# A change to a kernel

A Trainium2 kernel in Tile. Each change is traced through the code before it is run; then its result is given, and at the end why.

## The inputs

From the reference program:

~~~python
D_MODEL = 1024
BATCH = 1
SEQ = 512
DEPTH = 2
GRID_W = 64
CTX_LEN = 256
HEAD_DIM = 64
ROPE_BASE = 10000.0
NORM_EPS = 1e-6
NEG_INF = -1e30
Q_BLOCK = 128
DIFF_HEADS = 4
DIFF_WIDTH = DIFF_HEADS * 2 * HEAD_DIM
NA_HEADS = 8
NA_WIDTH = NA_HEADS * HEAD_DIM
NA_MAX_ROWS = 8
NA_COLS = 16
AB_Q_COLS = DIFF_WIDTH + NA_WIDTH
AB_IN = 3 * DIFF_WIDTH + 3 * NA_WIDTH
AB_OUT = DIFF_WIDTH + NA_WIDTH
GQA_HEADS = 16
GQA_KV_HEADS = 4
GQA_GROUP = GQA_HEADS // GQA_KV_HEADS
SWA_WINDOW = 128
C_Q_COLS = GQA_HEADS * HEAD_DIM
C_KV_COLS = GQA_KV_HEADS * HEAD_DIM
C_IN = C_Q_COLS + 2 * C_KV_COLS
FFN_HIDDEN = (8 * D_MODEL + 3 * 256 - 1) // (3 * 256) * 256
N_EVEN = (DEPTH + 1) // 2
N_ODD = DEPTH // 2
kernel_name = "hybrid_diffattn_natten_swa_prefix_trunk"
_drawn_inputs = setup_inputs
def setup_inputs(seed: int = 0) -> dict:
    key = jax.random.key(seed)
    ks = jax.random.split(key, 19)
    nrm = lambda k, shape, std: jax.random.normal(k, shape, jnp.float32) * std
    D = D_MODEL
    return {
        'x': nrm(ks[0], (BATCH, SEQ, D), 1.0),
        'c': nrm(ks[1], (BATCH, D), 1.0),
        'ctx': nrm(ks[2], (BATCH, CTX_LEN, D), 1.0),
        'c_ctx': nrm(ks[3], (D,), 1.0),
        'ada_w': nrm(ks[4], (DEPTH, D, 6 * D), 0.5 * D ** -0.5),
        'ada_b': nrm(ks[5], (DEPTH, 6 * D), 0.02),
        'norm_g': 1.0 + nrm(ks[6], (DEPTH, 2, D), 0.01),
        'w_in_ab': nrm(ks[7], (N_EVEN, D, AB_IN), D ** -0.5),
        'w_out_ab': nrm(ks[8], (N_EVEN, AB_OUT, D), AB_OUT ** -0.5),
        'diff_lambda': nrm(ks[9], (N_EVEN, 4, HEAD_DIM), 0.1),
        'diff_sub_g': 1.0 + nrm(ks[10], (N_EVEN, 2 * HEAD_DIM), 0.01),
        'na_rpb': nrm(ks[11], (N_EVEN, NA_HEADS, 2 * NA_MAX_ROWS - 1, 2 * NA_COLS - 1), 0.1),
        'w_in_c': nrm(ks[12], (N_ODD, D, C_IN), D ** -0.5),
        'w_out_c': nrm(ks[13], (N_ODD, C_Q_COLS, D), C_Q_COLS ** -0.5),
        'attn_sinks': nrm(ks[14], (N_ODD, GQA_HEADS), 0.5),
        'ffn_w1': nrm(ks[15], (DEPTH, D, FFN_HIDDEN), D ** -0.5),
        'ffn_w3': nrm(ks[16], (DEPTH, D, FFN_HIDDEN), D ** -0.5),
        'ffn_w2': nrm(ks[17], (DEPTH, FFN_HIDDEN, D), FFN_HIDDEN ** -0.5),
        'final_g': 1.0 + nrm(ks[18], (D,), 0.01),
    }
def setup_inputs(seed=0):
    import zlib
    import numpy as np
    out = dict(_drawn_inputs(seed))
    spreads = {}
    factors = {'norm_g': 8.0,
     'diff_lambda': 8.0,
     'diff_sub_g': 21.95,
     'na_rpb': 8.0,
     'attn_sinks': 8.0,
     'final_g': 32.686}
    for name, (base, spread) in spreads.items():
        noise = np.random.default_rng([zlib.crc32(name.encode()), seed]).standard_normal(out[name].shape)
        drawn = base * np.exp(spread * noise) if base else spread * noise
        out[name] = jnp.asarray(drawn.astype(out[name].dtype))
    for name, factor in factors.items():
        out[name] = (out[name] * factor).astype(out[name].dtype)
    return out
~~~

## The kernel

This version passes the check below. Parts that the changes do not touch are left out, as marked.

~~~python
from contextlib import ExitStack, nullcontext
import concourse.bass as bass
import concourse.tile as tile
from concourse import mybir
from concourse._compat import with_exitstack
from concourse.masks import make_identity
F32 = mybir.dt.float32
F32R = mybir.dt.float32r
AF = mybir.ActivationFunctionType
ALU = mybir.AluOpType
AX = mybir.AxisListType
PSUM = bass.MemoryType.PSUM
P = 128
D = 1024
KT = D // P
NX = 512
NC = 256
NT = NX + NC
# ... lines 19 to 26 left out
def f32(ap):
    return ap.bitcast(F32)
@with_exitstack
def tile_trunk(
    ctx: ExitStack,
    tc: tile.TileContext,
    xT: bass.AP,
    ctxT: bass.AP,
    cT: bass.AP,
    crow: bass.AP,
    ada_w: bass.AP,
    ada_wT0: bass.AP,
    ada_wT: bass.AP,
    ada_b: bass.AP,
    norm_g: bass.AP,
    final_g: bass.AP,
    sub_g: bass.AP,
    lam4: bass.AP,
    sinks: bass.AP,
    na_bias: bass.AP,
    rope: bass.AP,
    gmask: bass.AP,
    w_ab: bass.AP,
    wo_ab: bass.AP,
    w_c: bass.AP,
    wo_c: bass.AP,
    w1: bass.AP,
    w3: bass.AP,
    w2: bass.AP,
    out: bass.AP,
):
    nc = tc.nc
    const = ctx.enter_context(tc.tile_pool(name="const", bufs=1, reuse_waits="tile"))
    wpool = ctx.enter_context(tc.tile_pool(name="wpool", bufs=3, reuse_waits="tile"))
# ... lines 61 to 68 stand in the diff
    cr = [c2[k // 2][:, NC * (k % 2) : NC * (k % 2) + NC] for k in range(KT)]
    for k in range(KT):
        nc.sync.dma_start(xr[k], xT[:, k, :])
    ident = const.tile([P, P], F32, name="ident")
    make_identity(nc, ident)
    ones = const.tile([P, P], F32, name="ones")
    nc.vector.memset(ones, 1.0)
# ... lines 76 to 82 stand in the diff
    fg = const.tile([P, KT], F32, name="fg")
    sg8 = const.tile([P, 1], F32, name="sg8")
# ... lines 85 to 95 stand in the diff
        def __init__(self):
            self.items, self.raws, self.loaded, self.at = [], [], [], 0
            self.pools = {}
            self.small = set()
        def add(self, src, kind="w", eng=None):
            self.items.append((src, kind, eng or nc.vector))
        def add_made(self, srcs, fn, small=False):
            self.items.append((srcs, "made", fn))
            if small:
                self.small.add(len(self.items) - 1)
        def load(self, src):
            raw = self.pools["raw"]().tile([P, 1024], F32, tag="raw", name="raw")
            nc.sync.dma_start(raw if len(src.shape) == 2 else raw.rearrange("p (a n) -> p a n", a=src.shape[1]), src)
            return raw
        def request(self, upto):
            while len(self.raws) < min(upto, len(self.items)):
                src, kind, _ = self.items[len(self.raws)]
                if kind == "made":
                    self.raws.append([self.load(z) for z in src])
                    continue
                pool, tag = (self.pools["ada"], "ada") if kind == "ada" and self.pools.get("ada") else (wpool, "raw")
                raw = pool.tile([P, 1024], F32, tag=tag, name="raw")
                nc.sync.dma_start(raw, src)
                self.raws.append(raw)
        def make(self, upto):
            self.request(upto)
            while len(self.loaded) < min(upto, len(self.items)):
                raw, (_, kind, eng) = self.raws[len(self.loaded)], self.items[len(self.loaded)]
                if kind == "made":
                    self.loaded.append(eng(raw))
                    continue
# ... lines 127 to 143 left out
        def next(self, ahead=2, more=0):
            self.make(self.at + 1 + ahead)
            self.request(len(self.loaded) + more if more else min(self.at + 4, len(self.loaded) + 3))
            self.at += 1
            return self.loaded[self.at - 1]
        def part_tiles(self):
            pool = self.pools["parts"]()
            return [pool.tile([P, 1024], F32R, tag=z, name=z) for z in ("wh", "wl")]
    class Turns:
        def __init__(self, *pools):
            self.pools = list(pools)
        def __call__(self):
            self.pools.append(self.pools.pop(0))
            return self.pools[-1]
    S = Stream()
    def split(hi, lo, src, scale=1.0):
        nc.scalar.activation(hi, src, AF.Copy, scale=scale)
        return nc.vector.tensor_sub(lo, src, f32(hi))
    def split_by_dma(hi, lo, src):
        nc.scalar.activation(lo, src, AF.Copy, scale=-1.0)
        nc.gpsimd.dma_start(f32(lo), src, accum_op=ALU.add)
        nc.scalar.copy(hi, src)
    def mm3(ps, wh, wl, xh, xl, n=KT):
# ... lines 167 to 171 left out
    def keep_busy(ps, n, after=None):
        for _ in range(n):
            if after:
                with tc.issue_after(after.ins):
                    nc.tensor.matmul(ps[:, 0:P], ident, ones, start=True, stop=True)
            else:
                nc.tensor.matmul(ps[:, 0:P], ident, ones, start=True, stop=True)
    before = [None]
    def wo_slices(t, i):
        return [(lambda k, v=z.rearrange("p (i k m) -> p i k m", i=2, m=P)[:, i]: v[:, k, :]) for z in t]
    def wslice(t, m=P):
        v = t.rearrange("p (k m) -> p k m", m=m)
        return lambda k: v[:, k, :]
    def ada_mm(ps, raw, k, first, last):
        for j in range(4):
            nc.tensor.matmul(
                ps[32 * j : 32 * j + 32, 0:256], csil[:, k, :], raw[:, j * 256 : (j + 1) * 256], start=first, stop=last
            )
    def ada_out(sb, psum, pieces):
        pt = psum()
        for hh in range(2):
            nc.tensor.transpose(pt[:, hh * P : (hh + 1) * P], sb[:, hh * P : (hh + 1) * P], ident)
        for hh in range(2):
            src = pt[:, hh * P : (hh + 1) * P].rearrange("p (j w) -> p w j", w=32)[:, 0:2, :]
            for j0, nj, l, s, k0 in pieces:
                dst = mod[l][:, s, :, k0 : k0 + 2 * nj].rearrange("p v (j h) -> p v j h", h=2)[:, :, :, hh]
                b = adab[:, l, s, k0 : k0 + 2 * nj].rearrange("p (j h) -> p h j", h=2)[:, hh : hh + 1, :]
                nc.vector.tensor_add(dst, src[:, :, j0 : j0 + nj], b.to_broadcast([P, 2, nj]))
        for j0, nj, l, s, k0 in pieces:
            ada_scale(l, s, slice(k0, k0 + 2 * nj))
    def ada_scale(l, s, ks):
        if s in (1, 4):
            nk = ks.stop - ks.start
            nc.vector.scalar_tensor_tensor(
                amod[l][:, s // 3, :, ks],
                mod[l][:, s, :, ks],
                1.0,
                ng[:, l, s // 3 : s // 3 + 1, ks].to_broadcast([P, 2, nk]),
                op0=ALU.add,
                op1=ALU.mult,
            )
    def ada_rows(l, s, k, cs, raw, junk):
        col = mod[l][:, s, :, k : k + 1]
        nc.vector.scalar_tensor_tensor(junk, raw, 1.0, cs[0], op0=ALU.mult, op1=ALU.mult, accum_out=col[:, 0])
        nc.vector.scalar_tensor_tensor(junk, raw, 1.0, cs[1], op0=ALU.mult, op1=ALU.mult, accum_out=col[:, 1])
        if k == KT - 1:
            nc.vector.tensor_add(mod[l][:, s], mod[l][:, s], adab[:, l, s : s + 1, :].to_broadcast([P, 2, KT]))
            ada_scale(l, s, slice(0, KT))
    class PoolMap:
        def __init__(self, **tags):
            self.tags = tags
        def tile(self, shape, dtype, tag, name, **kw):
            pool, t, bufs = self.tags[tag]
            return pool.tile(shape, dtype, tag=t, name=name, bufs=bufs)
    def act_tables(name, after):
# ... lines 227 to 237 stand in the diff
    h_made = []
    def rstd_of(ps, accs, dim, pool):
# ... lines 240 to 245 stand in the diff
        nc.scalar.activation(t, ps[:, 0:n], AF.Ln, bias=epst, scale=1.0 / dim)
        nc.vector.tensor_scalar(v, ps[:, 0:n], 1.0 / dim, EPS, op0=ALU.mult, op1=ALU.add)
        nc.scalar.activation(y, t, AF.Exp, scale=-0.5)
        nc.scalar.activation(t, y, AF.Square)
        nc.vector.scalar_tensor_tensor(t, t, -0.5, v, op0=ALU.mult, op1=ALU.mult)
        nc.vector.scalar_tensor_tensor(y, t, 1.5, y, op0=ALU.add, op1=ALU.mult)
        return y
    def sq_sum(xs, pool, apart=False):
        n = xs[0].shape[-1]
        accs = [pool.tile([P, n], F32, tag=f"ns_a{e}", name="ns_a") for e in range(2)]
        for k, xk in enumerate(xs):
            e = int(k in (1, 3, 5))
            if k < 2:
                nc.scalar.activation(accs[e], xk, AF.Square)
                continue
            sq = pool.tile([P, n], F32, tag="ns_s", name="ns_s", bufs=2)
            nc.scalar.activation(sq, xk, AF.Square)
            if apart and k == KT - 1:
                return accs + [sq]
            if e:
                nc.gpsimd.tensor_add(accs[e], accs[e], sq)
            else:
                nc.vector.tensor_add(accs[e], accs[e], sq)
        return accs
    hb = [hpool.tile([P, 2, NT], F32R, name=f"hb{k}") for k in range(KT)]
    hx, hc = [t[:, :, 0:NX] for t in hb], [t[:, :, NX:NT] for t in hb]
    def h_make(k, h, xk, r, l, i, v, pool):
        n = h.shape[-1]
        t = pool.tile([P, n], F32, tag="ns_h", name="ns_h", bufs=2)
        b = mod[l][:, 3 * i, v, k : k + 1]
        nc.vector.scalar_tensor_tensor(t, xk, amod[l][:, i, v, k : k + 1], r, op0=ALU.mult, op1=ALU.mult)
        act = nc.scalar.activation(h[:, 0, :], t, AF.Identity, bias=b, scale=1.0)
        h_made.append((act, nc.vector.scalar_tensor_tensor(h[:, 1, :], t, b, f32(h[:, 0, :]), op0=ALU.add, op1=ALU.subtract)))
        return act
    xh = lambda k: hx[k][:, 0, :]
    xl = lambda k: hx[k][:, 1, :]
    ch = lambda k: hc[k][:, 0, :]
    cl = lambda k: hc[k][:, 1, :]
    def evac_pair(dst, col, n, src, scale):
        c = slice(col, col + n)
        for j in range(2):
            a = slice(64 * j, 64 * j + 64)
            nc.scalar.activation(dst[a, j, c], src[a, :], AF.Copy, scale=scale)
        for j in range(2):
            a, o = slice(64 * j, 64 * j + 64), slice(64 - 64 * j, 128 - 64 * j)
            nc.vector.scalar_tensor_tensor(
                dst[o, j, c], src[a, :], scale, f32(dst[a, j, c]), op0=ALU.mult, op1=ALU.subtract
            )
# ... lines 294 to 297 left out
    def rope_of(ps, pool, t=None):
        if t is None:
            t = pool.tile([P, NX], F32, tag="rt", name="rt", bufs=2)
        u = pool.tile([P, NX], F32, tag="ru", name="ru", bufs=1)
        nc.vector.stream_shuffle(u, ps, mask=SWAP16)
        nc.vector.tensor_mul(t, ps, cost)
        nc.gpsimd.tensor_mul(u, u, sint)
        nc.gpsimd.tensor_add(t, t, u)
        return t
# ... lines 307 to 327 left out
    def swap_halves(dst, src):
        nc.sync.dma_start(f32(dst[0:64]), f32(src[64:128]))
        nc.sync.dma_start(f32(dst[64:128]), f32(src[0:64]))
    def v_group(ps, g, w):
        for j in range(2):
            tt = 2 * g + j
            for k in range(KT):
                wh, wl = w[k // 4][0](k % 4), w[k // 4][1](k % 4)
                src = hc[k] if tt < 2 else hx[k]
                c = (tt if tt < 2 else tt - 2) * P
                a, b = src[:, 0, c : c + P], src[:, 1, c : c + P]
                nc.tensor.matmul(ps[:, j, :], a, wh, start=(k == 0), stop=False)
                nc.tensor.matmul(ps[:, j, :], b, wh, start=False, stop=False)
                nc.tensor.matmul(ps[:, j, :], a, wl, start=False, stop=(k == KT - 1))
# ... lines 342 to 426 left out
                hi, lo = [small_parts[0].tile([P, 512], F32R, tag=t, name=t) for t in ("wh", "wl")]
# ... lines 428 to 454 left out
    def weights0():
# ... lines 456 to 477 left out
        for j in (8, 10):
            S.add_made([w_c[j]], lambda raw: behind(*g_made, raw[0]))
        S.add_made([w_c[11]], lambda raw: behind(*h_made[3 - KT], raw[0]))
# ... lines 481 to 484 left out
    ada1 = [(0, 5, k) for k in range(KT // 2, KT)] + [(1, z, k) for z in range(6) for k in range(KT)]
    ada1_load, ada_raw = list(range(len(ada1))), []
    def ada_request(pool):
        if ada1_load:
            raw = pool.tile([P, 1024], F32, tag="ada", name="raw")
            nc.sync.dma_start(raw, ada_wT[KT // 2 + ada1_load.pop(0)])
            ada_raw.append(raw)
    with ExitStack() as st:
        sps = st.enter_context(tc.tile_pool(name="a_s", bufs=2, space=PSUM, reuse_waits="tile"))
        lin = st.enter_context(tc.tile_pool(name="a_lin", bufs=2, space=PSUM, reuse_waits="tile"))
        tps = st.enter_context(tc.tile_pool(name="a_t", bufs=2, space=PSUM, reuse_waits="tile"))
        linp = lambda: lin.tile([P, NX], F32, tag="lin", name="lin")
        tp = lambda shape=(P, 512): tps.tile(list(shape), F32, tag="t", name="t")
        sp2 = lambda shape=(P, 1024): sps.tile(list(shape), F32, tag="s", name="s")
        def add_qk(u, between=lambda: None):
            S.add(w_ab[8 + u if u < 4 else 12 + u])
            between()
            S.add(w_ab[u])
        def add_v(u):
            b = 12 + 2 * u if u < 2 else 16 + 2 * u
            S.add(w_ab[b])
            S.add(w_ab[b + 1])
        def add_ada0(b):
# ... lines 508 to 592 stand in the diff
                "q": sp.tile([P, 2, NT + 64], F32R, tag="q", name="q"),
            }
            if u < 4:
                units[u]["k2"] = sp.tile([P, 2, NT], F32R, tag="k2", name="k2", bufs=1)
        def qk_x(u, key, ps):
            col = NC + 64 if key == "q" and u >= 4 else NC
            scale = -0.125 if key == "q" else 1.0
            if u < 4:
                rt.append(rt.pop(0))
                ps = rope_of(ps, rp, rt[0])
            (evac_pair if u < 4 else evac_whole)(units[u][key], col, NX, ps, scale)
        def qk_c(u, key, w):
            wh, wl = w
            ps = linp()
            dst = units[u][key]
            mm3(ps[:, 0:NC], wh, wl, ch, cl)
            (evac_pair if u < 4 else evac_whole)(dst, 0, NC, ps[:, 0:NC], -0.125 if key == "q" else 1.0)
            if u < 4 and key == "k":
# ... lines 611 to 616 stand in the diff
                if key == "k":
                    qk_tiles(u)
                d["w"] = [wslice(t) for t in S.next()]
                ps = linp()
                mm3(ps, *d["w"], xh, xl)
                qk_x(u, key, ps)
            return [lambda: x("k"), lambda: qk_c(u, "k", d["w"]), lambda: x("q"), lambda: qk_c(u, "q", d["w"])]
        def v_pieces(u):
            d = {}
            def f(g):
                if g == 0:
                    d["w"] = vload()
                    vunits[u] = sp.tile([P, 6, 256], F32, tag="v", name="v")
                ps = linp().rearrange("p (t c) -> p t c", t=2)
                v_group(ps, g, d["w"])
                nc.scalar.copy(vunits[u][:, 2 * g : 2 * g + 2, :], ps)
            return [lambda g=g: f(g) for g in range(3)]
        def heads_of(u):
            return [[units[u][z][64 * c : 64 * c + 64] for c in range(2)] for z in ("q", "k")]
        def softmax_ctx(u):
            s = sp2((P, 2, 2, 256))
            if u < 4:
                q, k1, k2 = (units[u][z] for z in ("q", "k", "k2"))
                for c in range(2):
                    for i in range(2):
                        nc.tensor.matmul(s[:, c, i, :], q[:, c, i * P : (i + 1) * P], k1[:, c, 0:256], start=True, stop=False)
                        nc.tensor.matmul(s[:, c, i, :], q[:, c, i * P : (i + 1) * P], k2[:, c, 0:256], start=False, stop=True)
# ... lines 644 to 665 left out
        def diff_steps(u):
            at = ap.tile([P, NT], F32, tag="at", name="at")
            vc = slice((u % 2) * P, (u % 2) * P + P)
            steps = []
            def x_step(i):
                d = {}
                def a():
                    q, k1, k2 = (units[u][z] for z in ("q", "k", "k2"))
# ... lines 674 to 716 left out
            def cb():
# ... lines 718 to 728 left out
                sq = ap.tile([P, NT], F32, tag="p", name="sn_q", bufs=5)
# ... lines 730 to 752 left out
        def na_steps(u):
            at = ap.tile([P, NT], F32, tag="at", name="at")
            hv = [slice(64 * (2 * (u % 2) + c), 64 * (2 * (u % 2) + c) + 64) for c in range(2)]
            steps = []
            def x_step(j):
# ... lines 758 to 763 left out
                def a():
                    qh, kh = heads_of(u)
                    ql = [lambda a, t=t: t[:, a, NC + P * j : NC + P * (j + 1)] for t in qh]
                    bias = nbs[j % 2]
# ... lines 768 to 829 left out
            def cb():
                v = vunits[u // 2]
                pts = pt_tile(2, 4).rearrange("p z (a b) c -> p z a (b c)", b=2)
                for c in range(2):
                    t = tp((P, 2, 256))
                    for k in range(2):
                        for i in range(2):
                            nc.tensor.transpose(t[:, k, i * P : (i + 1) * P], d["p"][c][:, i, k * P : (k + 1) * P], ident)
                    if c:
                        nc.vector.tensor_copy(pts[:, c], t)
                    else:
                        nc.scalar.copy(pts[:, c], t)
                o = tp()
                values(o, [(lambda c, k=k: v[:, k, hv[c]], lambda c, k=k: pts[:, c, k, :], slice(0, NC)) for k in range(2)])
                nc.scalar.copy(at[:, 0:NC], o[:, 0:256])
                put_at(u, at)
            steps.append((ca, cb))
            return steps
        rows = [(s_, k) for s_ in range(2, 6) for k in range(KT)]
        last_sum = []
        def row_pieces(n):
            def f(s_, k):
                if (s_, k) == (2, 0):
                    load_rows([tables, rbuf])
                junk = rp.tile([P, NX], F32, tag="ru", name="junk", bufs=1).bitcast(mybir.dt.bfloat16)
                raw = S.next()
                if s_ < 5:
                    return ada_rows(0, s_, k, [tables, rbuf], raw, junk)
                with tc.issue_after(last_sum[0].ins):
                    ada_rows(0, s_, k, [tables, rbuf], raw, junk)
            out_ = []
            for _ in range(n):
                s_, k = rows.pop(0)
# ... lines 863 to 879 stand in the diff
            for li, l in enumerate(lists):
                keyed += [((i + 0.5) / len(l), li, f) for i, f in enumerate(l)]
            return [f for _, _, f in sorted(keyed, key=lambda z: z[:2])]
        def prep(m):
            def f():
                if m < KT - 1:
                    raw = ap.tile([P, NT], F32, tag="p", name="ar", bufs=5)
                    nc.sync.dma_start(raw, aT_dram[m])
                    parts = [(0, COLS, NC)]
                else:
                    raw = att0[m]
                    parts = [(0, COLS - 8, NC + 64), (COLS - 8, COLS, NC)]
                for c0, c1, a in parts:
                    z = [hx[m][:, i, :].rearrange("p (r c) -> p r c", r=ROWS)[:, :, c0:c1] for i in range(2)]
                    src = raw[:, a : a + ROWS * (c1 - c0)].rearrange("p (c r) -> p r c", r=ROWS)
                    nc.scalar.copy(z[0], src)
                    nc.vector.tensor_sub(z[1], src, f32(z[0]))
                split(hc[m][:, 0, :], hc[m][:, 1, :], raw[:, 0:NC])
            return f
        def wo_chunk(m, w, which, k0):
            wh, wl = wo_slices(w, m % 2)
            ps = linp()
            if which == "x":
                mm3(ps, wh, wl, lambda k: xh(k0 + k), lambda k: xl(k0 + k), 4)
                res, n, v = xr[m], NX, 0
                if k0 == 0:
                    xr[m] = res_tile()
                    rows_ = lambda z, a: z.rearrange(f"p ({a}) -> p r c", r=ROWS)
                    nc.vector.scalar_tensor_tensor(
                        rows_(xr[m], "r c"), rows_(ps, "r c"), mod[0][:, 2, 0, m : m + 1], rows_(res, "c r"), op0=ALU.mult, op1=ALU.add
# ... lines 910 to 950 left out
        held = []
# ... lines 952 to 960 left out
        nmap = PoolMap(
            ns_a0=(ap, "at", 2), ns_a1=(ap, "at", 2), ns_s=(ap, "p", 5), ns_h=(ap, "p", 5),
            ns_v=(ap, "at", 2), ns_y=(ap, "at", 2), ns_t=(ap, "p", 5),
# ... lines 964 to 970 left out
        nmap = PoolMap(
            ns_a0=(sp, "k1", 2), ns_a1=(sp, "k1", 2), ns_s=(sp, "v", 2), ns_h=(sp, "q", 2),
            ns_v=(sp, "k1", 2), ns_y=(sp, "k2", 1), ns_t=(sp, "v", 2),
# ... lines 974 to 978 left out
    with ExitStack() as st:
        H = NT // 2
        fp = st.enter_context(tc.tile_pool(name="f_work", bufs=1, reuse_waits="tile"))
        small_parts.append(st.enter_context(tc.tile_pool(name="f_parts", bufs=1, reuse_waits="tile")))
        spool0.append(res_tile())
        apool = st.enter_context(tc.tile_pool(name="f_ada", bufs=2, reuse_waits="tile"))
# ... lines 985 to 990 left out
        fpp = Turns(*[st.enter_context(tc.tile_pool(name=f"f_ps{i}", bufs=1, space=PSUM, reuse_waits="tile")) for i in range(8)])
# ... lines 992 to 999 left out
        class Carve:
            def __init__(self, places):
                sq = [2, 3]
                self.places = places
                self.tags = dict(ns_a0=[0], ns_a1=[1], ns_s=sq, ns_h=sq, ns_v=[4], ns_y=[5], ns_t=[0])
            def tile(self, shape, dtype, tag, name, **kw):
                turn = self.tags[tag]
                turn.append(turn.pop(0))
                return self.places[turn[-1]]
# ... lines 1009 to 1017 left out
            t = [apool.tile([P, 1024], F32, tag="ada", name="norm") for _ in range(2)] + [csr[1]]
# ... lines 1019 to 1083 left out
        def seven(c, u, first=lambda: None, late=False):
            def product(name, part):
                ps = fps()[:, 0:H]
                wh, wl = (wslice(z) for z in part)
# ... lines 1088 to 1097 left out
            p1, p2 = item("b11", "b21")
# ... lines 1099 to 1143 left out
        def down_last(js):
            w = [S.next(3 - i, 1) for i in range(4)]
            part = lambda i, m: [z[:, m * P : (m + 1) * P] for z in w[i]]
# ... lines 1147 to 1199 left out
    with ExitStack() as st:
        sps = st.enter_context(tc.tile_pool(name="g_s", bufs=2, space=PSUM, reuse_waits="tile"))
        lin = st.enter_context(tc.tile_pool(name="g_lin", bufs=1, space=PSUM, reuse_waits="tile"))
        tps = st.enter_context(tc.tile_pool(name="g_t", bufs=3, space=PSUM, reuse_waits="tile"))
        npool = st.enter_context(tc.tile_pool(name="g_norm", bufs=1, reuse_waits="tile"))
        kp = st.enter_context(tc.tile_pool(name="g_kv", bufs=1, reuse_waits="tile"))
        gp = st.enter_context(tc.tile_pool(name="g_work", bufs=2, reuse_waits="tile"))
        linp = lambda: lin.tile([P, NX], F32, tag="lin", name="lin")
        tp = lambda shape=(P, 512): tps.tile(list(shape), F32, tag="t", name="t")
# ... lines 1209 to 1212 left out
        k1 = kp.tile([P, 4, NT], F32R, name="gk1")
        k2 = kp.tile([P, 4, NT], F32R, name="gk2")
# ... lines 1215 to 1236 left out
        wv = [tuple(wslice(t, 256) for t in S.next(1 - i)) for i in range(2)]
# ... lines 1238 to 1244 left out
        def q_piece(m):
            def f():
                wh, wl = (wslice(t) for t in S.next())
# ... lines 1248 to 1256 left out
        def gqa_step(m, i):
# ... lines 1258 to 1261 left out
            def a():
                q = qs[m]
                small = lambda name: gp.tile([P, 2], F32, tag=name, name=name, bufs=4)
                mx, rs, es = small("mx"), small("rs"), small("es")
                pp = []
                for c in range(2):
# ... lines 1268 to 1274 left out
                    nc.vector.tensor_tensor_reduce(
                        out=sv, in0=sv, in1=gm0 if i == 0 else gm[:, 0 : 256 + nk], op0=ALU.add, op1=ALU.min,
                        scale=1.0, scalar=snk[:, 2 * m + c : 2 * m + c + 1], accum_out=mx[:, c : c + 1],
# ... lines 1278 to 1329 left out
        def wo1(m, w, c0, n, k0):
            wh, wl = wo_slices(w, m % 2)
# ... lines 1332 to 1362 left out
        held = []
# ... lines 1364 to 1380 left out
        nmap = PoolMap(
            ns_a0=(npool, "ns_a0", 1), ns_a1=(npool, "ns_a1", 1), ns_s=(npool, "ns_s", 2), ns_h=(gp, "gq", 4),
            ns_v=(gp, "p", 5), ns_y=(gp, "p", 5), ns_t=(gp, "p", 5),
# ... lines 1384 to 1390 left out
    with ExitStack() as st:
        fp = st.enter_context(tc.tile_pool(name="h_work", bufs=1, reuse_waits="tile"))
        npool = PoolMap(
            ns_a0=(fp, "s", 2), ns_a1=(fp, "s", 2), ns_s=(fp, "q", 2), ns_h=(fp, "q", 2),
            ns_v=(fp, "s", 2), ns_y=(fp, "s", 2), ns_t=(fp, "s4", 1),
        )
        wmore = st.enter_context(tc.tile_pool(name="h_parts", bufs=3, reuse_waits="tile"))
        rmore = st.enter_context(tc.tile_pool(name="h_raw", bufs=1, reuse_waits="tile"))
        spool.append(st.enter_context(tc.tile_pool(name="h_sums", bufs=2, reuse_waits="tile")))
        S.pools["parts"] = Turns(wmore, wmore, wmore, wpool, wpool, wpool)
        S.pools["raw"] = Turns(rmore, wpool, wpool, wpool)
        fpp = Turns(*[st.enter_context(tc.tile_pool(name=f"h_ps{i}", bufs=1, space=PSUM, reuse_waits="tile")) for i in range(8)])
        fps = lambda: fpp().tile([P, NX], F32, tag="f", name="f")
        H = NX // 2
# ... lines 1405 to 1460 left out
        def seven():
            def product(name, part, ps=None):
                ps = fps()[:, 0:H] if ps is None else ps
                wh, wl = (wslice(z) for z in part)
# ... lines 1465 to 1476 left out
            p1, p2 = two("b11", "b21")
# ... lines 1478 to 1481 left out
            g2, _ = two("t2", "b22", ps=(None, r3))
# ... lines 1483 to 1523 left out
        def final_norm(i):
            c = halves[i]
            pool = norm_tiles(i)
            sq = sq_sum([x1[k][:, c] for k in range(KT)], pool, apart=i == 1)
            ts = []
            for k in range(KT):
                if i == 0 and k % 2 == 0:
                    fo.append(fp.tile([P, 4, H], F32, tag=f"ts{k // 2}", name="fo"))
# ... lines 1532 to 1640 left out
def kernel(**inputs):
# ... lines 1642 to 1646 left out
    for name, a in _layout(inputs).items():
        arrays[f"in_{name}_dram"] = a
        args.append(nc.dram_tensor(f"in_{name}_dram", a.shape, mybir.dt.from_np(a.dtype), kind="ExternalInput").ap())
    args.append(nc.dram_tensor("out_0_dram", (P, KT, NX), F32, kind="ExternalOutput").ap())
# ... lines 1651 to 1655 left out
~~~

## The check

Each version is built for the chip and then run in the instruction-level simulator with its race detector on. The run must end, and the outputs must be finite and agree with the reference within bounds. A version can fail by a data race, a semaphore race, a deadlock, NaN or inf, wrong values, a read of memory that it has not written, or a refusal by the build. The simulator fills memory that was never written with NaN and refuses most reads of bytes that still belong to an earlier tile. Tile gives a tile its slot at its first write; tiles of one tag take their slots in the order in which the code first writes them, while other ready work may be reordered; a deadlock over slots is found when the kernel is built.

## Change 1, to the kernel above

~~~diff
--- before.py
+++ after.py
@@ -61,8 +61,14 @@
     hpool = ctx.enter_context(tc.tile_pool(name="hpool", bufs=1, reuse_waits="tile"))
     xpool = ctx.enter_context(tc.tile_pool(name="xpool", bufs=1, reuse_waits="tile"))
     dpool = ctx.enter_context(tc.tile_pool(name="dpool", bufs=1, space=bass.MemoryType.DRAM))
+    ENG = mybir.EngineType
+    by_hand = ExitStack()
+    by_hand.enter_context(tc.manual_schedule(engines={ENG.PE, ENG.DVE, ENG.Activation, ENG.Pool, ENG.SP}))
     craw = const.tile([P, KT, 32], F32, name="craw")
+    tables = const.tile([P, 2 * NX], F32, name="tables")
+    cost, sint = tables[:, 0:NX], tables[:, NX : 2 * NX]
     nc.sync.dma_start(craw, cT)
+    nc.sync.dma_start(tables[0:2, :], crow)
     res_tile = lambda: xpool.tile([P, NX], F32, tag="res", name="res", bufs=KT + KT // 2 + 1)
     xr = [res_tile() for _ in range(KT)]
     c2 = [res_tile() for _ in range(KT // 2)]
@@ -76,7 +82,9 @@
     epst = const.tile([P, 1], F32, name="epst")
     nc.vector.memset(epst, EPS)
     csil = craw
-    silu0 = nc.scalar.activation(csil, craw, AF.Silu)
+    nc.scalar.activation(csil, craw, AF.Silu)
+    nc.scalar.activation(tables[0:2, :], tables[0:2, :], AF.Silu)
+    nc.scalar.preload_act_table_set("natural_log_exp_and_others")
     crow_dram = dpool.tile([2, D], F32, name="crow_dram")
     adab = const.tile([P, 2, 6, KT], F32, name="adab")
     ng = const.tile([P, 2, 2, KT], F32, name="ng")
@@ -85,11 +93,7 @@
     snk = const.tile([P, 16], F32, name="snk")
     for t, src in ((adab, ada_b), (ng, norm_g), (fg, final_g), (sg8, sub_g), (snk, sinks)):
         nc.gpsimd.dma_start(t, src)
-    nc.vector.tensor_scalar_mul(sg8, sg8, 0.8)
-    nc.vector.tensor_scalar_mul(snk, snk, -1.0)
     neglam = const.tile([P, 1], F32, name="neglam")
-    tables = const.tile([P, 2 * NX], F32, name="tables")
-    cost, sint = tables[:, 0:NX], tables[:, NX : 2 * NX]
     mod = [const.tile([P, 6, 2, KT], F32, name=f"mod{l}") for l in range(2)]
     amod = [const.tile([P, 2, 2, KT], F32, name=f"amod{l}") for l in range(2)]
     class Stream:
@@ -227,11 +231,6 @@
         with tc.issue_after(after.ins):
             return nc.scalar.preload_act_table_set(name)
     exp_ln_tables = lambda after: act_tables("natural_log_exp_and_others", after)
-    nc.sync.dma_start(tables[0:2, :], crow)
-    with tc.issue_after(silu0.ins):
-        silu1 = nc.scalar.activation(tables[0:2, :], tables[0:2, :], AF.Silu)
-    nc.sync.dma_start(crow_dram, tables[0:2, :])
-    exp_ln_tables(silu1)
     def load_rows(cs):
         for v in range(2):
             nc.gpsimd.dma_start(cs[v], crow_dram[v : v + 1, :].to_broadcast([P, D]))
@@ -240,6 +239,8 @@
         n = accs[0].shape[-1]
         for i, a in enumerate(accs):
             nc.tensor.matmul(ps[:, 0:n], ones, a, start=i == 0, stop=i == len(accs) - 1)
+        return rstd_from(ps, n, dim, pool)
+    def rstd_from(ps, n, dim, pool):
         v = pool.tile([P, n], F32, tag="ns_v", name="ns_v")
         y = pool.tile([P, n], F32, tag="ns_y", name="ns_y")
         t = pool.tile([P, n], F32, tag="ns_t", name="ns_t")
@@ -508,85 +509,18 @@
             for k in range(KT):
                 src = ada_w[0, k * P : (k + 1) * P, 0 : 2 * D].rearrange("p (s n) -> p s n", s=2)
                 S.add(src[:, :, b * 512 : (b + 1) * 512], "raw" if (k < 3, k > 4)[b] else "ada")
+        def add_raw(j):
+            S.add_made([w_ab[j]], lambda raw: raw[0])
         add_ada0(0)
-        add_qk(0)
-        S.add(w_ab[12])
+        for j in (8, 0, 12):
+            add_raw(j)
         add_ada0(1)
-        S.add(w_ab[13])
+        add_raw(13)
         units, vunits = {}, {}
         sp = st.enter_context(tc.tile_pool(name="a_stack", bufs=2, reuse_waits="tile"))
         rp = st.enter_context(tc.tile_pool(name="a_rope", bufs=1, reuse_waits="tile"))
         rbuf = rp.tile([P, 2 * NX], F32, name="rbuf")
         rt = [rbuf[:, 0:NX], rbuf[:, NX : 2 * NX]]
-        with ExitStack() as s0:
-            p0 = s0.enter_context(tc.tile_pool(name="p0", bufs=1, reuse_waits="tile"))
-            p1 = PoolMap(ns_v=(p0, "ns_v", 1), ns_y=(p0, "ns_yc", 1), ns_t=(p0, "ns_t", 1))
-            S.pools["ada"] = s0.enter_context(tc.tile_pool(name="p0_ada", bufs=5, reuse_waits="tile"))
-            S.request(KT)
-            nc.gpsimd.dma_start(cost, rope[0, 0])
-            nc.gpsimd.dma_start(sint, rope[0, 1])
-            def ada0_mm(b):
-                ps = tp()
-                for k in range(KT):
-                    ada_mm(ps, S.next(0), k, k == 0, k == KT - 1)
-                    S.request(min(S.at + 8, 2 * KT + 3))
-                return ps
-            def ada0_h(b, ps):
-                sb = p0.tile([P, NX], F32, tag="ns_s", name="ada_acc", bufs=2)[:, 0:256]
-                nc.vector.tensor_copy(sb, ps[:, 0:256])
-                ada_out(sb, tp, [(0, 2, 0, 0, 4 * b), (2, 2, 0, 1, 4 * b)])
-                for k in range(4 * b, 4 * b + 4):
-                    h_make(k, hx[k], xr[k], rx, 0, 0, 0, p0)
-            ps = ada0_mm(0)
-            rx = rstd_of(tp(), sq_sum(xr, p0), D, p0)
-            ada0_h(0, ps)
-            keep_busy(tp(), 10)
-            wk, wq, wv = S.next(), S.next(), S.next()
-            psk, psq = linp(), linp()
-            psv = [sp2((P, 2, 512)) for _ in range(2)]
-            wv = [tuple(wslice(t, 256) for t in wv)]
-            def part(ks):
-                for ps, w in ((psk, wk), (psq, wq)):
-                    wh, wl = (wslice(t) for t in w)
-                    for k in ks:
-                        nc.tensor.matmul(ps, wh(k), xh(k), start=(k == 0), stop=False)
-                        nc.tensor.matmul(ps, wh(k), xl(k), start=False, stop=False)
-                        nc.tensor.matmul(ps, wl(k), xh(k), start=False, stop=(k == KT - 1))
-                for t in range(4):
-                    c = slice(t * P, (t + 1) * P)
-                    for k in ks:
-                        wh, wl = wv[k // 4][0](k % 4), wv[k // 4][1](k % 4)
-                        a, b = hx[k][:, 0, c], hx[k][:, 1, c]
-                        nc.tensor.matmul(psv[t // 2][:, t % 2, 0:256], a, wh, start=(k == 0), stop=False)
-                        nc.tensor.matmul(psv[t // 2][:, t % 2, 0:256], b, wh, start=False, stop=False)
-                        nc.tensor.matmul(psv[t // 2][:, t % 2, 0:256], a, wl, start=False, stop=(k == KT - 1))
-            for k in range(0, KT, 2):
-                nc.sync.dma_start(c2[k // 2].rearrange("p (a b) -> p a b", a=2), ctxT[:, k : k + 2, :])
-            part(range(4))
-            rc = rstd_of(tp(), sq_sum(cr, p0), D, p1)
-            for k in range(4):
-                h_make(k, hc[k], cr[k], rc, 0, 0, 1, p0)
-            ada0_h(1, ada0_mm(1))
-            keep_busy(tp(), 9)
-            wv.append(tuple(wslice(t, 256) for t in S.next()))
-            part(range(4, KT))
-            for k in range(4, KT):
-                h_make(k, hc[k], cr[k], rc, 0, 0, 1, p0)
-            del S.pools["ada"]
-            lamt = p0.tile([P, 4, 64], F32, name="lamt")
-            nc.gpsimd.dma_start(lamt, lam4)
-            lprod = p0.tile([P, 2, 64], F32, name="lprod")
-            lsum = p0.tile([P, 2], F32, name="lsum")
-            lv = lamt.rearrange("p (a b) d -> p a b d", b=2)
-            nc.vector.tensor_mul(lprod, lv[:, :, 0, :], lv[:, :, 1, :])
-            nc.vector.tensor_reduce(lsum, lprod, axis=AX.X, op=ALU.add)
-            nc.scalar.activation(lsum, lsum, AF.Exp)
-            nc.vector.scalar_tensor_tensor(
-                neglam, lsum[:, 1:2], -0.2, lsum[:, 0:1], op0=ALU.add, op1=ALU.subtract
-            )
-        ap = st.enter_context(tc.tile_pool(name="a_work", bufs=2, reuse_waits="tile"))
-        small = lambda name, n: ap.tile([P, n], F32, tag=name, name=name, bufs=4)
-        asml = st.enter_context(tc.tile_pool(name="a_small", bufs=1, reuse_waits="tile"))
         def qk_tiles(u):
             units[u] = {
                 "k": sp.tile([P, 2, NT], F32R, tag="k1", name="k1"),
@@ -611,6 +545,183 @@
                 swap_halves(units[u]["k2"], dst)
             elif u >= 4 and key == "q":
                 nc.gpsimd.tensor_copy(dst[:, :, NC : NC + 64], dst[:, :, NC + NX : NT + 64])
+        with ExitStack() as s0:
+            p0 = s0.enter_context(tc.tile_pool(name="p0", bufs=1, reuse_waits="tile"))
+            p1 = PoolMap(ns_v=(p0, "ns_s", 2), ns_y=(p0, "ns_y", 1), ns_t=(p0, "ns_t", 1))
+            S.pools["ada"] = s0.enter_context(tc.tile_pool(name="p0_ada", bufs=5, reuse_waits="tile"))
+            S.pools["raw"] = Turns(wpool)
+            S.request(KT)
+            nc.sync.dma_start(crow_dram, tables[0:2, :])
+            S.request(2 * KT + 3)
+            psk, psq = linp(), linp()
+            psv = [sp2((P, 2, 512)) for _ in range(2)]
+            psx = tp()
+            def busy(n):
+                for _ in range(n):
+                    nc.tensor.matmul(psk[:, 0:P], ident, ones, start=True, stop=True)
+            for k in range(KT):
+                sq = p0.tile([P, NX], F32, tag="ns_s", name="ns_s", bufs=2)
+                nc.scalar.activation(sq, xr[k], AF.Square)
+                nc.tensor.matmul(psx, ones, sq, start=k == 0, stop=k == KT - 1)
+            nc.vector.tensor_scalar_mul(sg8, sg8, 0.8)
+            nc.vector.tensor_scalar_mul(snk, snk, -1.0)
+            rx = rstd_from(psx, NX, D, p0)
+            wide = sp.tile([P, 2 * NT], F32, tag="k1", name="xs")
+            xs = c2 + [wide[:, NX * i : NX * i + NX] for i in range(3)] + [sp.tile([P, 6 * 256], F32, tag="v", name="xs")[:, 0:NX]]
+            def scaled(k):
+                return xs[k]
+            for k in range(4):
+                nc.vector.tensor_mul(scaled(k), xr[k], rx)
+            def ada0_mm(ps, k):
+                ada_mm(ps, S.next(0), k, k == 0, k == KT - 1)
+            def ada0_copy(ps):
+                sb = p0.tile([P, NX], F32, tag="ns_t", name="ada_acc")[:, 0:256]
+                nc.vector.tensor_copy(sb, ps[:, 0:256])
+                return sb
+            def x_hi(k):
+                nc.scalar.activation(
+                    hx[k][:, 0, :], scaled(k), AF.Identity, bias=mod[0][:, 0, 0, k : k + 1], scale=amod[0][:, 0, 0, k : k + 1]
+                )
+            def x_lo(k):
+                nc.vector.scalar_tensor_tensor(
+                    scaled(k), scaled(k), amod[0][:, 0, 0, k : k + 1], f32(hx[k][:, 0, :]), op0=ALU.mult, op1=ALU.subtract
+                )
+                nc.gpsimd.tensor_scalar(hx[k][:, 1, :], scaled(k), mod[0][:, 0, 0, k : k + 1], 1.0, op0=ALU.add, op1=ALU.mult)
+            def w_tiles(raw, pool=None):
+                pool = pool or wpool
+                return [pool.tile([P, 1024], F32R, tag=t, name=t) for t in ("wh", "wl")] + [raw]
+            def w_hi(w):
+                nc.scalar.copy(w[0], w[2])
+            def w_lo(w):
+                nc.vector.tensor_sub(w[1], w[2], f32(w[0]))
+            ps0 = tp()
+            for k in range(KT):
+                ada0_mm(ps0, k)
+                busy(0 if k < 3 else 6)
+            sb = ada0_copy(ps0)
+            wk, wq, wv0 = (w_tiles(S.next(0)) for _ in range(3))
+            w_hi(wk)
+            ada_out(sb, tp, [(0, 2, 0, 0, 0), (2, 2, 0, 1, 0)])
+            busy(10)
+            def prod(ps, w, k, kind):
+                v = w[kind == "lh"].rearrange("p (k m) -> p k m", m=P)[:, k, :]
+                r = hx[k][:, int(kind == "hl"), :]
+                nc.tensor.matmul(ps, v, r, start=k == 0 and kind == "hh", stop=k == KT - 1 and kind == "hl")
+            def prods(*items):
+                for w, kind, ks in items:
+                    for k in ks:
+                        prod(psk if w is wk else psq, w, k, kind)
+            def v_x(t, w, ks):
+                c = slice(t * P, (t + 1) * P)
+                o = psv[t // 2][:, t % 2, 0:256]
+                for k in ks:
+                    wh, wl = (z.rearrange("p (k m) -> p k m", m=256)[:, k % 4, :] for z in w[0:2])
+                    a, b = hx[k][:, 0, c], hx[k][:, 1, c]
+                    nc.tensor.matmul(o, a, wh, start=k == 0, stop=False)
+                    nc.tensor.matmul(o, a, wl, start=False, stop=False)
+                    nc.tensor.matmul(o, b, wh, start=False, stop=k == KT - 1)
+            x_hi(0)
+            w_lo(wk)
+            x_hi(1)
+            w_hi(wq)
+            x_lo(0)
+            x_lo(1)
+            x_hi(2)
+            x_hi(3)
+            w_lo(wq)
+            x_lo(2)
+            x_lo(3)
+            for k in range(0, KT, 2):
+                nc.sync.dma_start(c2[k // 2].rearrange("p (a b) -> p a b", a=2), ctxT[:, k : k + 2, :])
+            S.request(2 * KT + 4)
+            w_hi(wv0)
+            w_lo(wv0)
+            for k in range(4, KT):
+                nc.vector.tensor_mul(scaled(k), xr[k], rx)
+            lo4, hi4 = (0, 1), (2, 3)
+            prods((wk, "hh", lo4), (wk, "lh", lo4), (wq, "hh", lo4), (wk, "hl", lo4), (wq, "hl", lo4), (wq, "lh", lo4))
+            ps1 = tp()
+            ada0_mm(ps1, 0)
+            prods((wk, "hh", hi4), (wk, "lh", hi4), (wq, "hh", hi4))
+            ada0_mm(ps1, 1)
+            prods((wq, "lh", hi4), (wk, "hl", hi4), (wq, "hl", hi4))
+            ada0_mm(ps1, 2)
+            v_x(0, wv0, range(4))
+            ada0_mm(ps1, 3)
+            v_x(1, wv0, range(4))
+            for k in range(4, KT):
+                ada0_mm(ps1, k)
+            v_x(2, wv0, (0, 1))
+            sb = ada0_copy(ps1)
+            wv1 = w_tiles(S.next(0), p0)
+            w_hi(wv1)
+            ada_out(sb, tp, [(0, 2, 0, 0, 4), (2, 2, 0, 1, 4)])
+            v_x(2, wv0, (2, 3))
+            v_x(3, wv0, range(4))
+            for k in range(4, KT):
+                x_hi(k)
+            for k in range(4, KT):
+                x_lo(k)
+            w_lo(wv1)
+            for k in range(4, KT):
+                prods((wk, "hh", (k,)), (wk, "lh", (k,)), (wq, "hh", (k,)), (wq, "lh", (k,)))
+            prods((wk, "hl", range(4, KT)), (wq, "hl", range(4, KT)))
+            nc.gpsimd.dma_start(cost, rope[0, 0])
+            nc.gpsimd.dma_start(sint, rope[0, 1])
+            t = p0.tile([P, NX], F32, tag="ns_v", name="ns_a")
+            accs = [t[:, NC * e : NC * e + NC] for e in range(2)]
+            for k in range(KT):
+                if k < 2:
+                    nc.scalar.activation(accs[k], cr[k], AF.Square)
+                    continue
+                sq = p0.tile([P, NX], F32, tag="ns_s", name="ns_s", bufs=2)[:, 0:NC]
+                nc.scalar.activation(sq, cr[k], AF.Square)
+                nc.vector.tensor_add(accs[k % 2], accs[k % 2], sq)
+            qk_tiles(0)
+            ropes = [rope_of(ps, z, t) for ps, z, t in ((psk, rp, rt[0]), (psq, PoolMap(ru=(p0, "ns_s", 2)), rt[1]))]
+            v_x(0, wv1, range(4, KT))
+            v_x(1, wv1, range(4, KT))
+            rc = rstd_of(tp(), accs, D, p1)
+            v_x(2, wv1, range(4, KT))
+            v_x(3, wv1, range(4, KT))
+            for k in range(4):
+                h_make(k, hc[k], cr[k], rc, 0, 0, 1, p0)
+            evac_pair(units[0]["k"], NC, NX, ropes[0], 1.0)
+            for k in range(4, KT):
+                h_make(k, hc[k], cr[k], rc, 0, 0, 1, p0)
+            pck, pcq = linp(), linp()
+            for k in range(KT):
+                for ps, w in ((pck, wk), (pcq, wq)):
+                    wh, wl = (z.rearrange("p (k m) -> p k m", m=P)[:, k, :] for z in w[0:2])
+                    nc.tensor.matmul(ps[:, 0:NC], wh, ch(k), start=k == 0, stop=False)
+                    nc.tensor.matmul(ps[:, 0:NC], wl, ch(k), start=False, stop=False)
+                    nc.tensor.matmul(ps[:, 0:NC], wh, cl(k), start=False, stop=k == KT - 1)
+            evac_pair(units[0]["k"], 0, NC, pck[:, 0:NC], 1.0)
+            swap_halves(units[0]["k2"], units[0]["k"])
+            evac_pair(units[0]["q"], NC, NX, ropes[1], -0.125)
+            evac_pair(units[0]["q"], 0, NC, pcq[:, 0:NC], -0.125)
+            vunits[0] = sp.tile([P, 6, 256], F32, tag="v", name="v")
+            ps = tp().rearrange("p (t c) -> p t c", t=2)
+            v_group(ps, 0, [tuple(wslice(z, 256) for z in w[0:2]) for w in (wv0, wv1)])
+            for t in range(2):
+                nc.scalar.copy(vunits[0][:, 2 + 2 * t : 4 + 2 * t, :], psv[t][:, :, 0:256])
+            nc.scalar.copy(vunits[0][:, 0:2, :], ps)
+            del S.pools["ada"]
+            lamt = p0.tile([P, 2 * NC], F32, tag="ns_s", name="lamt", bufs=2)[:, 0:NC].rearrange("p (a d) -> p a d", d=64)
+            nc.gpsimd.dma_start(lamt, lam4)
+            lprod = p0.tile([P, NX], F32, tag="ns_v", name="lprod")[:, 0:P].rearrange("p (a d) -> p a d", d=64)
+            lsum = p0.tile([P, 2], F32, name="lsum")
+            lv = lamt.rearrange("p (a b) d -> p a b d", b=2)
+            nc.vector.tensor_mul(lprod, lv[:, :, 0, :], lv[:, :, 1, :])
+            nc.vector.tensor_reduce(lsum, lprod, axis=AX.X, op=ALU.add)
+            nc.scalar.activation(lsum, lsum, AF.Exp)
+            nc.vector.scalar_tensor_tensor(
+                neglam, lsum[:, 1:2], -0.2, lsum[:, 0:1], op0=ALU.add, op1=ALU.subtract
+            )
+        by_hand.close()
+        ap = st.enter_context(tc.tile_pool(name="a_work", bufs=2, reuse_waits="tile"))
+        small = lambda name, n: ap.tile([P, n], F32, tag=name, name=name, bufs=4)
+        asml = st.enter_context(tc.tile_pool(name="a_small", bufs=1, reuse_waits="tile"))
         def qk_pieces(u):
             d = {}
             def x(key):
@@ -863,17 +974,6 @@
                 S.add(ada_wT0[s_ - 2, k] if s_ < 5 else ada_wT[k], "ada")
                 out_.append(lambda s_=s_, k=k: f(s_, k))
             return out_
-        qk_tiles(0)
-        qk_x(0, "k", psk)
-        qk_x(0, "q", psq)
-        vunits[0] = sp.tile([P, 6, 256], F32, tag="v", name="v")
-        for t in range(2):
-            nc.scalar.copy(vunits[0][:, 2 + 2 * t : 4 + 2 * t, :], psv[t][:, :, 0:256])
-        qk_c(0, "k", [wslice(t) for t in wk])
-        qk_c(0, "q", [wslice(t) for t in wq])
-        ps = linp().rearrange("p (t c) -> p t c", t=2)
-        v_group(ps, 0, wv)
-        nc.scalar.copy(vunits[0][:, 0:2, :], ps)
         def merged(*lists):
             n = sum(len(l) for l in lists)
             keyed = []
~~~

### Trace

**1. The hunks in order.**
- Pools: `manual_schedule` opens for PE, DVE, Activation, Pool and SP. `tables` moves up, and `crow` is loaded into `tables[0:2]`.
- Silu: two Silu activations, then a table preload. `silu0` goes.
- `sg8` and `snk` scalings leave this place.
- The old `crow` load, second Silu, `crow_dram` store and preload go.
- `rstd_of` is split; `rstd_from` takes a ready PSUM sum.
- Layer-0 prologue: weights 8, 0, 12, 13 become raw items. The old `s0` block goes, and `ap`, `small`, `asml` move later.
- New `s0` block: p0 tags ns_s(2), ns_t, ns_v, ns_y, wh, wl, ns_h(2), lsum; PSUM tags s, lin, t; stack tags k1, q, k2, v.
- The unit-0 tail (`qk_tiles(0)` to `vunits[0]`) moves into that block.

**2. Silu row path.** `nc.sync.dma_start(tables[0:2, :], crow)` writes, Silu works in place, and `nc.sync.dma_start(crow_dram, tables[0:2, :])` reads. `cost` and `sint` overwrite the same bytes later, by `nc.gpsimd.dma_start(cost, rope[0, 0])`. That DMA is traced after the store, on the same tile, so Tile gives it the wait. Both Silus precede the preload; the printed activations after it are Square, Identity, Copy, Ln and Exp. No stale table is seen.

**3. Stream items and raw slots.** Items: 8 ada (k 0–2 raw, 3–7 ada), w8, w0, w12, 8 ada (0–4 ada, 5–7 raw), w13; 20 in all, which is `2 * KT + 4`. The raw tag (3 slots) is first written as a0, a1, a2, w8, w0, w12, b5, b6, b7, w13. The ada tag (5 slots) holds a3–a7, then b0–b4.

Can SP, now in order, block for ever? w8 waits for a0's matmul; b0 for a3's. b5 waits for `w_lo(wk)`, b6 for `w_lo(wq)`, b7 for `w_lo(wv0)`. The ctx DMAs into `c2` stand behind b7 on SP. DVE up to `w_lo(wv0)` runs rstd, four scalings, the ada copy and adds, `w_lo(wk)`, `x_lo(0..3)` and `w_lo(wq)`; none reads ctx. ACT up to `w_hi(wv0)` runs squares, w_hi and x_hi, none needing ctx. So SP gets past b7, then ctx. w13 waits for b5's matmul, `ada0_mm(ps1, 5)`; neither it nor the work ahead of it on PE needs ctx or w13 from SP. No cycle.

**4. `next(0)` counts.** At item i, `make(i+1)` appends one, then `request(min(i+4, i+4))`. Item 8 asks for 12 and item 10 for 14, with 19 already requested. Item 11 follows the explicit request for 20. No request runs out of turn. `load` uses `S.pools["raw"]()`, set to `Turns(wpool)` before the first request.

**5. PSUM tag t (2 slots).** First writes: psx, ps0, pt0, ps1, pt1, rc's sum, v_group. pt0 needs psx free, and rstd's reads come before. ps1 needs ps0's copy, traced before. pt1 needs pt0's adds. The rc sum needs ps1's copy; v_group needs pt1's adds. Each release stands earlier on DVE or ACT. Tag lin: psk, psq, then pck, pcq after both ropes read the first pair. Tag s: psv takes 2 x 2 banks, so 4+2+2 = 8 banks.

**6. Accumulation flags.** `busy` writes psk[:, 0:128] before the products. The first `prod` on psk is k=0 "hh" with start=True, and a `first_mm` clears the `has_written` bits of its whole bank on the 32-partition quadrants that it writes (here all four) and then overwrites, so the filler vanishes. For both weights hh, lh and hl each cover k 0–3, then 4–7; the last is hl at k=7 with stop. For psv, each t has its own bank: t=0 runs wv0 k 0–3, then wv1 k 4–7; t=2 is split (0,1), (2,3), then 4–7. Start falls once. All 24 products occur per output.

**7. The normalised x.** `scaled(k) = xr[k]*rx`, hi = scaled*amod + mod, then scaled becomes scaled*amod − hi, and Pool writes that plus mod into `hx[k][:, 1, :]`. Algebra matches `h_make`. Does subtracting before adding the bias lose digits? The difference is about the size of mod, rounded in fp32, far below the residual that the pair keeps. Pool touches SBUF only; the ScalarE scale and bias are `[P, 1]` operands, which the Trainium skill's ScalarE page allows.

**8. Buffers xs.** k 0–3 use c2; 4–6 use `wide` (3*512 = 1536 = 2*NT); 7 uses the v tile. The ctx DMA into c2 must follow Pool's read of scaled(0..3); that read is traced before the DMA on the same tile, so the order is tracked. `units[0]["k"]` and `vunits[0]` take the second slots of k1 and v. Tile sizes are 6144 bytes either way.

**9. p0 tags.** ns_s: 8 squares, 6 ctx squares, the second rope's u, rc's v, lamt. u needs the fifth ctx square freed, v the sixth, both read by earlier DVE adds; lamt needs u, read by Pool's add. `PoolMap.tile` swallows `bufs=1`, so bufs stays 2. ns_t: rx's t, two ada_acc, rc's t; each predecessor is read by DVE or a transpose that comes first. ns_v: rx's v, accs, lprod. ns_y: rx, last read by scaling 7, then rc's y. Space: 4096+3*2048+8192+2048 = 20480 bytes plus lsum, against the old block's 4096+4096+2048+2048+1024+2048+4096+1024+512 = 20992 plus lsum. It shrinks.

**10. In-order DVE against PE at the middle.** `sb = ada0_copy(ps1)` waits for PE's b7 matmul. PE before it runs products needing `w_lo` and `x_lo(0..3)`, and v_x needing `w_lo(wv0)`; all precede the copy on DVE. ACT's `w_hi(wv1)` waits for w13, whose slot b5 frees before. The ropes wait for hl at k=7, needing Pool's `x_lo(7)`, and Pool's earlier work waits on nothing later. Closed.

**11. Unit 0's tail.** k is written at columns 256–767 from ropes[0] and 0–255 from pck before `swap_halves`, so every copied byte is written. q gets −0.125 in both parts, as `qk_x` and `qk_c` give. The last 64 q columns stay unwritten; the printed unit-0 read is `q[:, c, i * P : (i + 1) * P]`, inside 0–255, while x reads are among left-out lines. `rt` was formerly rotated twice, which restores the order; now it is not rotated.

**12. Names.** `h_made` still gains ctx pairs but loses eight x pairs; the printed use counts from the end, `h_made[3 - KT]`, and is evaluated later. `ap`, `small` and `asml` are created before the printed functions that call them run. Any other use of `silu0` would fall in left-out lines.

**13. Weighing.** No fault was found. The riskiest access is the SP queue behind b5–b7, with ctx stuck after them; it closes because `w_lo(wv0)` needs nothing loaded after them. The next is c2's reuse, closed by the tracked reads of `scaled(k)` traced before the ctx DMA. What remains is the manual order in the builder, which the Trainium skill does not cover. A pass is expected.

Verdict before the run: it passes the check (chance of passing: 77 in 100).

### Result

The version passed the check. It also gave the right result on a Trainium2 chip.

## Why change 1 passed

A near version deadlocked:

~~~text
DeadlockException: Deadlock detected!
Tile raw_186 (needed by I-187, InstDMACopy from kernel.py::122) is waiting for a slot of tag 'raw' (without tag= or offset=, a tile's tag is its name) of pool 'wpool' (bufs=3); all of that tag's slots are held by raw_170, raw_172, raw_174.
If the tiles on a line above must be live at the same time, raise bufs= for their tag or give some of them another tag.
  line 1751, in kernel: with tile.TileContext(nc, schedule_with_timeline_sim=True) as tc:
~~~

From that version to this one:

~~~diff
--- before.py
+++ after.py
@@ -554,7 +554,4 @@
             nc.sync.dma_start(crow_dram, tables[0:2, :])
             S.request(2 * KT + 3)
-            for k in range(0, KT, 2):
-                nc.sync.dma_start(c2[k // 2].rearrange("p (a b) -> p a b", a=2), ctxT[:, k : k + 2, :])
-            S.request(2 * KT + 4)
             psk, psq = linp(), linp()
             psv = [sp2((P, 2, 512)) for _ in range(2)]
@@ -635,4 +632,7 @@
             x_lo(2)
             x_lo(3)
+            for k in range(0, KT, 2):
+                nc.sync.dma_start(c2[k // 2].rearrange("p (a b) -> p a b", a=2), ctxT[:, k : k + 2, :])
+            S.request(2 * KT + 4)
             w_hi(wv0)
             w_lo(wv0)
~~~

The easiest break is the in-order SP queue around `c2`. `xs = c2 + ...` makes `scaled(0..3)` write the buffers that the ctx DMA later fills. The printed version issues `ctxT[:, k : k + 2, :]` after `x_lo(3)`, so ctx waits for the scaled data to be read, and no earlier DVE work waits for ctx.

The near version issued ctx straight after `S.request(2 * KT + 3)`. The message says `raw_186` waits for slots held by `raw_170`, `raw_172`, `raw_174`. With ids rising by two a load, `raw_186` is eight loads after `raw_170`. That fits w8, w0, w12 as holders and b5 as the waiter (three raw items, five ada items, then b5), so likely that pair.

b5 needs `w_lo(wk)` on DVE. DVE reaches it only after `nc.vector.tensor_mul(scaled(k), xr[k], rx)`, whose write to `c2` was then traced after the ctx write and had to wait for it. ctx stood behind b5 on SP: a cycle.

The deciding rule comes from the code (`manual_schedule` with SP and DVE in the set) and the message. Had it built, `scaled` would also have overwritten ctx before `cr` was read (not run).

The trace in hindsight. The forecast was right. Steps 3 and 8 decided it. Step 3 follows b5 to `w_lo(wk)` and puts ctx behind b7. It tests only whether DVE or ACT "reads ctx"; the near version's edge is a write to `c2` after ctx, which step 8 covers by the trace order. Recounted: ten raw loads on three slots, eight PSUM banks, 20480 against 20992 bytes, and request targets 12 and 14 all hold. Open doubts that the pass settles: the builder's handling of the manual order (step 13), and the left-out x reads of q and other uses of `silu0` (steps 11 and 12), which rested on unseen lines.

To carry over. When loads are hoisted in a hand-ordered queue and reuse a buffer as scratch, check write-after-write as well as reads: a load stuck behind a slot wait must not be one that the slot's releaser, or work ahead of it on its engine, has to follow.
